# A change to a kernel

A Trainium2 kernel in raw Bass. Each change is traced through the code before it is run; then its result is given, and at the end why.

## The inputs

From the reference program:

~~~python
D_MODEL = 1024
BATCH = 1
SEQ = 512
DEPTH = 1
DEC_BATCH = 8
DEC_SEQ = 4
PAST_LEN = 4096
PAGE_SIZE = 128
MIX_WIDTH = D_MODEL
GROUP_W = MIX_WIDTH // 4
D_FF = 2816
NORM_EPS = 1e-6
A_CONV = 3
A_COLS = 3 * GROUP_W
B_CONV = 31
B_LN_EPS = 1e-5
B_COLS = 2 * GROUP_W
C_HEAD = 64
C_HEADS = GROUP_W // C_HEAD
C_DECAY_LORA = 32
C_A_LORA = 32
C_V_LORA = 16
C_G_LORA = 64
C_GN_EPS = 64e-5
C_COLS = 3 * GROUP_W + C_DECAY_LORA + C_A_LORA + C_G_LORA
POOL_WINDOWS = (2, 4, 8, 16)
POOL_GROUPS = len(POOL_WINDOWS)
POOL_GW = GROUP_W // POOL_GROUPS
POOL_BUF = max(POOL_WINDOWS) - 1
D_COLS = GROUP_W
IN_COLS = A_COLS + B_COLS + C_COLS + D_COLS
kernel_name = 'hymba_style_conv_rwkv7_pool_macaron_decoder_step'
~~~

The reference program's inputs, by name, type and shape:

~~~text
x_prompt: float32 [1, 512, 1024]
x_sample: float32 [8, 4, 1024]
state_conv_a: float32 [1, 8, 2, 256]
state_conv_b: float32 [1, 8, 30, 256]
state_shift_c: float32 [1, 8, 896]
state_wkv_c: float32 [1, 8, 4, 64, 64]
state_pool_d: float32 [1, 8, 15, 256]
ffn1_pre_g: float32 [1, 1024]
ffn1_post_g: float32 [1, 1024]
ffn1_w_gate: float32 [1, 1024, 2816]
ffn1_w_up: float32 [1, 1024, 2816]
ffn1_w_down: float32 [1, 2816, 1024]
mix_pre_g: float32 [1, 1024]
mix_post_g: float32 [1, 1024]
w_in: float32 [1, 1024, 2432]
w_out: float32 [1, 1024, 1024]
a_conv_w: float32 [1, 3, 256]
b_conv_w: float32 [1, 31, 256]
b_conv_b: float32 [1, 256]
b_ln_g: float32 [1, 256]
b_ln_b: float32 [1, 256]
c_mu: float32 [1, 896]
c_w0: float32 [1, 256]
c_w2: float32 [1, 32, 256]
c_a0: float32 [1, 256]
c_a2: float32 [1, 32, 256]
c_g2: float32 [1, 64, 256]
c_v0: float32 [0, 256]
c_v1: float32 [0, 256, 16]
c_v2: float32 [0, 16, 256]
c_k_k: float32 [1, 256]
c_k_a: float32 [1, 256]
c_r_k: float32 [1, 4, 64]
c_ln_g: float32 [1, 256]
c_ln_b: float32 [1, 256]
d_w: float32 [1, 4, 64, 64]
d_scale: float32 [1, 256]
ffn2_pre_g: float32 [1, 1024]
ffn2_post_g: float32 [1, 1024]
ffn2_w_gate: float32 [1, 1024, 2816]
ffn2_w_up: float32 [1, 1024, 2816]
ffn2_w_down: float32 [1, 2816, 1024]
~~~

## The kernel

This version passes the check below. Parts that the changes do not touch are left out, as marked.

~~~python
import numpy as np
from contextlib import ExitStack
import concourse.bass as bass
from concourse import mybir
F32 = mybir.dt.float32
F32R = mybir.dt.float32r
ALU = mybir.AluOpType
ACT = mybir.ActivationFunctionType
MUL, ADD, SUB = ALU.mult, ALU.add, ALU.subtract
P = 128
D = 1024
KD = D // P
NP_, NB, NT = 512, 8, 4
# ... lines 14 to 81 left out
def program(nc, a, o):
    with ExitStack() as ctx:
        sems = {}
        def S(name):
            if name not in sems:
                sems[name] = ctx.enter_context(nc.semaphore(name))
            return sems[name]
# ... lines 89 to 173 left out
        s0t = at("wkv", "s0t", [2, NB, C])
# ... lines 175 to 191 left out
        ps = ctx.enter_context(nc.psum_tensor("ps", [P, 8, 512], F32))
# ... lines 193 to 208 left out
        def load(sp, u0, i, s, src, k):
            sp.wait_ge(S("w_lo"), i * 4 + (u0 + s + 1))
            sp.dma_start(raw[:, s % RAW, 0:k, :].rearrange("p k n -> p (k n)"), src).then_inc(S(f"w_full{s % RAW}"), 16)
        def split_hi(act, u0, i, s, k, skip=0):
            loads = (u0 + s) // RAW + 1 - (SKIP % RAW == s % RAW and u0 + s > SKIP)
            act.wait_ge(S(f"w_full{s % RAW}"), i * 32 + 16 * loads)
            act.wait_ge(S("unit_done"), i * 4 + (u0 + s + 1))
            act.activation(wh[:, s % 4, 0:k, :], raw[:, s % RAW, 0:k, :], ACT.Copy
                           ).then_inc(S("w_hi"), 1 + skip)
        def split_lo(dve, u0, i, s, k, skip=0):
            dve.wait_ge(S("w_hi"), i * 4 + (u0 + s + 1))
            dve.tensor_tensor(wl[:, s % 4, 0:k, :], raw[:, s % RAW, 0:k, :], wh[:, s % 4, 0:k, :].bitcast(F32), SUB
                              ).then_inc(S("w_lo"), 1 + skip)
        def split_ready(pe, u0, i, s):
            pe.wait_ge(S("w_lo"), i * 4 + (u0 + s + 1 + RAW))
        def unit_done(eng, u0, i, s):
            eng.wait_ge(S("unit_done"), i * 4 + (u0 + s + 1 + SPL))
        def product(pe, out, s, order, right_h, right_l, before=None, opens=True, closes=True, parts=(0, 1)):
# ... lines 227 to 419 left out
        def last_units_pe(pe, n, u0, first, order, right_h, right_l, free):
            for d in range(4, KD):
                split_ready(pe, u0, 0, first + d)
# ... lines 423 to 581 left out
        def ffn_sp(sp, q, u0, begun=0):
            u = u0
# ... lines 584 to 592 left out
        def ffn_pe(pe, q, u0, n):
            u, dn = u0, 0
# ... lines 595 to 678 left out
        def ffn_act(act, q, u0, n):
            u = u0
# ... lines 681 to 716 left out
        def ffn_dve(dve, q, u0, n):
            u = u0
# ... lines 719 to 729 left out
                if q and g == 0:
                    split_lo(dve, u + 4, 0, 0, KD)
                    hidden_dve(dve, q, u, 0, f0, 0)
                    for s in range(1, 2 * nf - 4):
                        split_lo(dve, u + 4, s // 4, s % 4, KD)
                        if s % 2:
                            hidden_dve(dve, q, u, s // 4, f0, 1 + s % 4 // 2)
                else:
                    hidden_dve(dve, q, u, 0, f0, 0)
                    with dve.Fori(0, nf // 2 - 1) as i:
                        for s in range(4):
                            split_lo(dve, u + 4, i, s, KD)
                            if s % 2:
                                hidden_dve(dve, q, u, i, f0, 1 + s // 2)
                u += 2 * nf
                for s in range(KD):
                    split_lo(dve, u, 0, s, nf)
                    if s == 1:
                        hidden_dve(dve, q, u - 2 * nf, 0, f0, nf - 1)
                    if s >= 2 and (g < 2 or s < 5):
                        down_dve(dve, q, u, g, s - 2, n)
                    if g == 2 and s == 6:
                        down_dve(dve, q, u, g, 3, n)
                u += KD
            squares_dve(dve, n, 3)
            def leave_half(h, d):
                if h:
                    unit_done(dve, u - KD, 0, d)
                else:
                    dve.wait_ge(S("half_done"), 4 * (n // 2) + d - 3)
                dve.wait_ge(S(f"d_out{q}"), 4 + KD + d + 1)
                c = part_of(h)
                dve.tensor_tensor(f[:, d, c], ps[:, 2 * (d - 4) + h, 0:H], f[:, d, c], ADD).then_inc(S("f_half"), 1)
            if n == 5:
                final_dve(dve, leave_half)
            else:
                hand_over_dve(dve, n, u, leave_half)
        def in_pair(m):
            return m if m < 4 else m % 2
        OUT_D, OUT_A = 5, 4
        OUT0 = NIN + 1
        def in_out(eng, m):
            eng.wait_ge(S("in_dve"), m + 1)
        def steps(t, at_, pad):
            return t[..., at_:at_ + NB * (pad + NT)].rearrange("p (b c) -> p b c", c=pad + NT)[:, :, pad:]
        def comp(t):
            return t.rearrange("p (b c) -> p b c", c=NT)
        def pieces(dst, m, at_, pad):
            src = pair(in_pair(m))
            return ((dst[:, pad:pad + H], src[:, 0], rb[:, 0:H]), (dst[:, pad + H:pad + NP_], src[:, 1, 0:HP], rb[:, H:NP_]),
                    (steps(dst, at_, pad), comp(src[:, 1, HP:H]), comp(rb[:, NP_:N])))
        class Chain:
            def __init__(self, eng, name):
                self.eng, self.name, self.n = eng, name, 0
            def __call__(self, ins):
                self.n += 1
                ins.then_inc(S(self.name), 1)
                self.eng.wait_ge(S(self.name), self.n)
        def mixer_sp(sp):
            for m in range(NIN):
                load(sp, MIX0, 0, m, a["w_in"][m], KD)
# ... lines 791 to 796 stand in the diff
                    in_out(sp, DD1)
                    ds_ = db[:, :, 527:].rearrange("p i (b c) -> p i b c", c=19)
                    for i in range(2):
                        sp.dma_start(o["o_d"][:, i, 0:15], db[:, i, 512:527]).then_inc(S("out_d"), 16)
                        sp.dma_start(o["o_d"][:, i, 15:].rearrange("p (b c) -> p b c", c=15), ds_[:, i, :, 4:]).then_inc(S("out_d"), 16)
            for m in range(4):
                load(sp, MIX0, 0, OUT0 + m, a["w_out"][m], KD)
            sp.wait_ge(S("au"), 2)
            us = ub[:, :, 514:].rearrange("p i (b c) -> p i b c", c=6)
# ... lines 806 to 812 stand in the diff
                sp.dma_start(o["o_b"][:, i, 0:30], zb[:, i, 512:542]).then_inc(S("out"), 16)
                sp.dma_start(o["o_b"][:, i, 30:].rearrange("p (b c) -> p b c", c=30), zs[:, i, :, 4:]).then_inc(S("out"), 16)
            for m in range(4, KD):
                load(sp, MIX0, 0, OUT0 + m, a["w_out"][m], KD)
            sp.wait_ge(S("c_s"), NC_)
            sp.dma_start(o["o_sp"], sfin[:]).then_inc(S("out"), 16)
            sp.wait_ge(S("q10"), 2)
            sp.dma_start(o["o_ss"], s0t[:]).then_inc(S("out"), 16)
        def tap(eng, k, p):
            w = par[:, PCOL["bw"] + 2 * k + p:PCOL["bw"] + 2 * k + p + 1]
            z1 = zb[:, p, k:k + NP_]
            y1 = yb[:, p, 0:NP_]
            if k == 0:
                return eng.tensor_scalar(y1, z1, w, par_("bb", p), MUL, ADD)
            return eng.scalar_tensor_tensor(y1, z1, w, y1, MUL, ADD)
        wide = tmp2[:, 1, 0:NB // 2 * NT * CONVB].rearrange("p (b t k) -> p b t k", b=NB // 2, k=CONVB)
        def windows(eng, n):
            if n >= 8:
                return eng.tensor_scalar(yb[:, n - 8, DT], yb[:, n - 8, DT], par_("bb", n - 8), None, ADD)
            n, what = divmod(n, 2)
            p, h = divmod(n, 2)
            if what == 0:
                z = zb[:, p, 542:].rearrange("p (b c) -> p b c", c=34)[:, 4 * h:4 * h + 4, 0:NT]
                over = bass.AP(z.tensor, z.offset, [list(d) for d in z.ap] + [[1, CONVB]])
                w = par[:, PCOL["bw"] + p:PCOL["bw"] + 2 * CONVB:2].unsqueeze(1).unsqueeze(1)
                return eng.tensor_tensor(wide, over, w.to_broadcast([P, NB // 2, NT, CONVB]), MUL)
            return eng.tensor_reduce(comp(yb[:, p, DT])[:, 4 * h:4 * h + 4], wide, mybir.AxisListType.X, ADD)
        def mixer_pool(pool):
            pool.wait_ge(S("in_sta"), 16)
            pool.wait_ge(S("n_rb"), 5)
            pool.wait_ge(S("h_x_new"), 2 * KD)
            z = lambda name, k, c: stap[:, SCOL[name]:SCOL[name] + 2 * NB * c].rearrange("p (i b c) -> p i b c", i=2, c=c)[:, k]
            pool.memset(pc[:, :, 0:1], 0.0)
            pool.tensor_copy(pc[:, :, 513:].rearrange("p i (b c) -> p i b c", c=5)[:, :, :, 0],
                             stap[:, 0:7 * NB].rearrange("p (i b) -> p i b", b=NB)).then_inc(S("pads"), 1)
            pool.memset(ub[:, :, 0:2], 0.0)
            pool.memset(zb[:, :, 0:30], 0.0)
            for i in range(2):
                pool.tensor_copy(ub[:, i, 514:].rearrange("p (b c) -> p b c", c=6)[:, :, 0:2], z("u", i, 2))
                last = pool.tensor_copy(zb[:, i, 542:].rearrange("p (b c) -> p b c", c=34)[:, :, 0:30], z("z", i, 30))
            last.then_inc(S("pads"), 1)
            in_out(pool, V1)
            s3 = so[:, 0:7 * (1 + NB)].rearrange("p (i c) -> p i c", i=7)
            pool.tensor_copy(s3[:, :, 0:1], pc[:, :, 512:513])
            pool.tensor_copy(s3[:, :, 1:], pc[:, :, 513:].rearrange("p i (b c) -> p i b c", c=5)[:, :, :, 4]).then_inc(S("so"), 1)
            pool.wait_ge(S("xm"), 7)
            pool.wait_ge(S("so"), 1)
            pool.memset(db[:, :, 0:15], 0.0)
            for i in range(2):
                last = pool.tensor_copy(db[:, i, 527:].rearrange("p (b c) -> p b c", c=19)[:, :, 0:15], z("d", i, 15))
            last.then_inc(S("pads"), 1)
            in_out(pool, DD1)
            pool.wait_ge(S("lora"), 6)
            pool.wait_ge(S("pads"), 3)
            pool.tensor_tensor(d1[:, :, 1:], db[:, :, 1:], db[:, :, :-1], ADD).then_inc(S("pool_d"), 1)
            pool.wait_ge(S("pool_d"), 1)
            pool.tensor_tensor(d2[:, :, 3:], d1[:, :, 3:], d1[:, :, 1:-2], ADD).then_inc(S("pool_d"), 1)
            pool.wait_ge(S("pool_d"), 2)
            pool.tensor_tensor(d1[:, 1, 7:], d2[:, 1, 7:], d2[:, 1, 3:-4], ADD).then_inc(S("pool_d"), 1)
            pool.wait_ge(S("pool_d"), 3)
            pool.tensor_tensor(d2[64:P, 1, 15:], d1[64:P, 1, 15:], d1[64:P, 1, 7:-8], ADD).then_inc(S("pool_d"), 1)
            do = Chain(pool, "pool_steps")
            pool.wait_ge(S("pool_d"), 4)
            pool.wait_ge(S("fac"), 2)
            pool.wait_ge(S("out_d"), OUT_D * 16)
            pool.wait_ge(S("out_a"), OUT_A * 16)
            in_out(pool, NIN - 2)
            do(pool.memset(sst[:], 0.0))
            for t in range(4):
                wkv_pool(pool, t, do)
        NSTAGE = 13
# ... lines 884 to 890 stand in the diff
                STAGES.append((t, s))
                if t < 3 and s in (8, 9):
# ... lines 893 to 899 stand in the diff
            step = BESIDE.get((t, s), "none")
            if step[0] in "qx":
                TURNS[0].append((step[0], int(step[1:])))
            if step in ("b_mean", "b_var"):
                TURNS[0].append(("b", 0 if step == "b_mean" else 1))
        TURNS[0].append(("b", 2))
        def side(name):
            return 1 if name in TURNS[1] else 0
        def bank(name, p):
            return ps[:, 2 * (1 - side(name)) + p]
        def left(pe, name, p):
            if name[0] == "r":
                pe.wait_ge(S(f"r{name[2]}"), 2 * name[1] + p + 1)
            elif name[0] == "q":
                pe.wait_ge(S(f"q{name[1]}"), p + 1)
            elif name[0] == "x":
                pe.wait_ge(S("q10"), name[1] + 1)
            else:
                pe.wait_ge(S(("b_cen", "b_dev", "b_norm")[name[1]]), (2, 1, 2)[name[1]])
        def freed(pe, name, p):
            turns = TURNS[side(name)]
            n = turns.index(name) - 1
            while n >= 0 and turns[n][0] == "x" and turns[n][1] != p:
                n -= 1
            if n >= 0:
                left(pe, turns[n], p)
        def freed_all(pe, k):
            for name in TURNS[1 - k][-2:]:
                for p in range(2):
                    left(pe, name, p)
        def wait_job(eng, t, s, p):
            eng.wait_ge(S("job"), 2 * STAGES.index((t, s)) + p + 1)
        hp = [slice(0, 64), slice(64, P)]
        HC = "p (h c) -> p h c"
        def span(t, c):
            return slice(P * t + C * c, P * t + C * c + C)
        def keys(of, rows, p, t, c):
            return of[p][rows, 2 * P * t + P * c:2 * P * t + P * c + P]
        def rows(c):
            return hp[1 - c]
        def cols(c):
            return slice(C * (1 - c), C * (1 - c) + C)
        def wkv_pe(pe, t, s):
            tok_ = slice(P * t, P * t + P)
            def job(p):
                freed(pe, ("r", t, s), p)
                return bank(("r", t, s), p)
            for p in range(2):
                if s == 0:
                    b = job(p)
                    for c in range(2):
                        pe.transpose(b[:, P * c:P * c + P], keys(hk, slice(0, P), p, t, c), ident)
                    last = pe.transpose(b[:, 2 * P:3 * P], v[:, p, tok_], ident)
                elif s == 1:
                    continue
                elif s == 2:
                    b = job(p)
                    pe.wait_ge(S("tt1"), t + 1)
                    for h in range(2):
                        for c in range(2):
                            last = pe.matmul(b[hp[c], C * h:C * h + C], tt_[hp[c], t % 2, p, 1, h], ident[hp[c], C * c:C * c + C],
# ... lines 961 to 984 left out
                            last = pe.matmul(b[h][:, at_:at_ + P].rearrange("p (a n) -> p a n", a=2), keys(sk, hp[h], p, t, c),
                                             ar[hp[h], p, :, span(t, c)], start=True, stop=True)
                last.then_inc(S("job"), 2)
            if (t, s) == (1, 4):
                in_out(pe, NIN - 1)
            if s == 4:
                if t >= 2:
                    pe.wait_ge(S("c_u"), 2 * (t - 2) + 2)
                for p in range(2):
                    pe.wait_ge(S("ak"), 2 * t + 2)
                    pe.wait_ge(S("r0"), 2 * t + p + 1)
                    for h in range(2):
                        k = P * p + C * h
                        for c in range(2):
                            last = pe.matmul(ps[rows(c), 4 + t % 2, k:k + C], akb[hp[c], p, h], bv[hp[c], t % 2, p, 2, C * h:C * h + C],
                                             start=k == 0, stop=t == 0, skip_group_check=True)
                if t == 0:
                    last.then_inc(S("c_injob"), 1)
        def chain_pe(pe, t, hop):
            if hop == "none":
                return
            k = t % 2
            if hop in ("in0", "in1"):
                c = int(hop[2])
                ch = 2 * t + c
                if ch:
                    pe.wait_ge(S("c_s"), ch)
                    for p in range(2):
                        last = pe.matmul(ps[rows(c), 4 + k, P * p:P * p + P], ar[:, p, 0, span(t, c)], sst[:, (ch - 1) % 2, p],
                                         start=False, stop=True, skip_group_check=True)
                    last.then_inc(S("c_injob"), 1)
                    pe.wait_ge(S("dg"), 2 * t + c)
                    for p in range(2):
                        pe.matmul(ps[:, 6, P * p:P * p + P], dg[:, p, c], sst[:, (ch - 1) % 2, p], start=p == 0, stop=False,
                                  skip_group_check=True)
                if c == 1:
                    out_pe(pe, t, 0)
            elif hop in ("u0", "u1"):
                c = int(hop[1])
                pe.wait_ge(S("c_in"), 2 * t + c + 1)
                for p in range(2):
                    pe.wait_ge(S("r12"), 2 * t + p + 1)
                    for h in range(2):
                        q = P * p + C * h
                        last = pe.matmul(ps[rows(c), 4 + k, 256 + q:256 + q + C], tf[rows(c), p, h],
                                         rhs[rows(c), p, C * h:C * h + C], start=True, stop=True)
                last.then_inc(S("c_ujob"), 1)
            elif hop in ("s0", "s1"):
                c = int(hop[1])
                ch = 2 * t + c
                pe.wait_ge(S("uv"), t + 1)
                pe.wait_ge(S("c_u"), ch + 1)
                for p in range(2):
                    last = pe.matmul(ps[:, 6, P * p:P * p + P], bv[:, k, p, c], uv[:, k, p, c], start=ch == 0 and p == 0, stop=True,
                                     skip_group_check=True)
                last.then_inc(S("c_sjob"), 1)
            else:
                out_pe(pe, t, 1)
        def out_pe(pe, t, c):
            ch, k = 2 * t + c, t % 2
            if c == 0 and t:
# ... lines 1046 to 1051 stand in the diff
                    pe.matmul(ps[:, 7, own], sst[:, (ch - 1) % 2, p], ar[:, p, 1, span(t, c)], start=p + c == 0, stop=False,
                              skip_group_check=True)
                for h in range(2):
                    last = pe.matmul(ps[hp[h], 7, own], uv[:, k, p, c, C * h:C * h + C], rbk[:, k, p, h, cols(c)],
                                     start=ch == 0 and p == 0, stop=True, skip_group_check=True)
            if c == 1:
                last.then_inc(S("c_yjob"), 1)
        def wkv_act(act, t, s):
            def done(p):
                wait_job(act, t, s, p)
                return bank(("r", t, s), p)
            for p in range(2):
                if s == 0:
                    act.activation(bv[:, t % 2, p].rearrange("p a b -> p (a b)"), done(p)[:, 0:3 * P], ACT.Copy).then_inc(S("r0"), 1)
                if s == 2:
                    act.activation(tt_[:, t % 2, p, 0], done(p)[:, 0:P].rearrange(HC, h=2), ACT.Copy).then_inc(S("r2"), 1)
                if s in (4, 6, 8, 10):
                    act.activation(tt_[:, t % 2, p].rearrange("p k h c -> p (k h c)"), done(p)[:, 0:2 * P], ACT.Copy).then_inc(S(f"r{s}"), 1)
                if s == 12:
                    act.activation(tf[:, p], done(p)[:, P:2 * P].rearrange(HC, h=2), ACT.Copy).then_inc(S("r12"), 1)
        yc = ar[:, :, 0, :]
        def chain_act(act, t, hop):
            k = t % 2
            two = "p (a b) -> p a b"
            if hop in ("in0", "in1"):
                c = int(hop[2])
                act.wait_ge(S("c_injob"), 2 * t + c + 1)
                act.activation(rhs[rows(c)], ps[rows(c), 4 + k, 0:256].rearrange(two, a=2), ACT.Copy).then_inc(S("c_in"), 1)
# ... lines 1080 to 1085 stand in the diff
                act.wait_ge(S("c_sjob"), ch + 1)
                act.wait_ge(S("pool_steps"), 1)
                for h in range(2):
                    dst = sst[hp[h], ch % 2, :, C * h:C * h + C] if ch < NC_ - 1 else sfin[hp[h]]
                    last = act.activation(dst, ps[hp[h], 6, 0:256].rearrange(two, a=2)[:, :, C * h:C * h + C], ACT.Copy)
                last.then_inc(S("c_s"), 1)
            if hop == "y":
                act.wait_ge(S("c_yjob"), t + 1)
                act.activation(yc[:, :, P * t:P * t + P], ps[:, 7, 0:256].rearrange(two, a=2), ACT.Copy).then_inc(S("y_out"), 1)
        def wkv_pool(pool, t, do):
            for s in range(NSTAGE):
                if s == 0:
                    pool.wait_ge(S("r0"), 2 * t + 2)
                    do(pool.tensor_copy(uv[0:64, t % 2, :, 0], bv[0:64, t % 2, :, 2]))
                    do(pool.tensor_copy(uv[64:P, t % 2, :, 1], bv[64:P, t % 2, :, 2]))
                    pool.sem_inc(S("uv"), 1)
                q_pool(pool, BESIDE.get((t, s), "none"), do)
            for c in range(2):
                if t or c:
                    if t:
                        pool.wait_ge(S("c_s"), 2 * t)
                    for p in range(2):
                        do(pool.tensor_scalar(dg[:, p, c], ident, pend[:, p, 2 * t + c:2 * t + c + 1], None, MUL))
                    pool.sem_inc(S("dg"), 1)
        def wkv_dve(dve, t, s, fill):
            def done(p):
                wait_job(dve, t, s, p)
                return bank(("r", t, s), p)
            def scores(u):
                return ps[:, 2:4].rearrange("p h (i c w k) -> p h i c w k", i=2, c=2, w=2)
            def own(u, c, kind):
                return scores(u)[hp[c if kind == "b" else 1 - c], :, :, c, 0]
            hik = "p i h k -> p h i k"
            strict = C_("mask", C).unsqueeze(1).unsqueeze(1)
            if s == 1:
                wait_job(dve, t, s, 1)
                for c in range(2):
                    dve.tensor_tensor(nib[hp[c], t % 2].rearrange(hik), own(t, c, "b"), strict[hp[c]].to_broadcast([64, 2, 2, C]), MUL
                                      ).then_inc(S("near"), 1)
                four = nib[:, t % 2].rearrange("p i h k -> p (i h) k")
                dve.wait_ge(S("near"), 3 * t + 2)
                dve.tensor_tensor(four, four, C_("idc", C).unsqueeze(1).to_broadcast([P, 4, C]), ADD).then_inc(S("near"), 1)
                dve.wait_ge(S("near"), 3 * t + 3)
                dve.tensor_tensor(tt_[:, t % 2, :, 1], nib[:, t % 2], C_("lev", C).unsqueeze(1).unsqueeze(1).to_broadcast([P, 2, 2, C]), MUL
                                  ).then_inc(S("tt1"), 1)
            elif s % 2:
                l = s // 2
                for p in range(2):
                    dve.tensor_tensor(xx[:, p], done(p)[:, 0:P].rearrange(HC, h=2),
                                      C_("lev", C, l * C).unsqueeze(1).to_broadcast([P, 2, C]), MUL).then_inc(S(f"r{s}"), 1)
            if (t, s) == (0, 1) or s == 11 and t < 3:
                u = t if s == 1 else t + 1
                for c in range(2):
                    r = hp[1 - c]
                    dve.tensor_tensor(akb[r].rearrange(hik), own(u, c, "k"), strict[r].to_broadcast([64, 2, 2, C]), MUL).then_inc(S("ak"), 1)
                upto = C_("mask", P, C).rearrange(HC, h=2).unsqueeze(1).to_broadcast([P, 2, 2, C])
                for h in range(2):
                    dve.tensor_tensor(rbk[:, u % 2, :, h].rearrange("p i (c k) -> p i c k", c=2), scores(u)[:, h, :, :, 1], upto, MUL
                                      ).then_inc(S("r1"), 1)
            if s % 2 and (s > 1 or t == 0):
                fill(FILL[(t, s)])
        DT = slice(NP_, N)
# ... lines 1148 to 1152 left out
        def q_pe(pe, step):
# ... lines 1154 to 1157 left out
            for p in range(2):
# ... lines 1159 to 1172 left out
                if step == "q3":
                    b = job(3, p)
                    pe.wait_ge(S("in_s0"), 16)
                    for h in range(2):
                        for n in range(NB):
                            own = slice(NP_ + NT * n, NP_ + NT * n + NT)
                            last = pe.matmul(b[hp[h], 0:2 * NS].rearrange("p (k t) -> p k t", k=2)[:, :, NT * n:NT * n + NT],
                                             s0t[hp[h], p, n], ar[hp[h], p, :, own], start=True, stop=True)
# ... lines 1181 to 1233 left out
            if step == "b_mean":
# ... lines 1235 to 1243 left out
                last.then_inc(S("b_mean"), 1)
            if step == "b_var":
# ... lines 1246 to 1252 left out
            if step == "b_root":
# ... lines 1254 to 1260 left out
        def q_act(act, step):
# ... lines 1262 to 1265 left out
            if step == "y0":
# ... lines 1267 to 1269 left out
            if step in ("y0", "y1", "y2", "y3"):
# ... lines 1271 to 1273 left out
            for p in range(2):
# ... lines 1275 to 1290 left out
                if step == "b_mean":
                    act.wait_ge(S("b_cen"), p + 1)
                    act.activation(tmp2[:, p], yb[:, p], ACT.Square).then_inc(S("b_sq"), 1)
            if step == "b_var":
# ... lines 1295 to 1311 left out
        def q_dve(dve, step):
            if step in ("y0", "y1", "y2", "y3"):
# ... lines 1314 to 1316 left out
            for p in range(2):
# ... lines 1318 to 1345 left out
                if step == ("x0", "x1")[p]:
                    wait_q(dve, 10, p)
                    for n in range(NB):
                        last = dve.scalar_tensor_tensor(s0t[:, p, n], s0t[:, p, n], pend[:, p, NC_ + n:NC_ + n + 1],
                                                        bank(("x", p), p)[:, C * n:C * n + C], MUL, ADD)
                    last.then_inc(S("q10"), 1)
            if step == "b_root":
# ... lines 1353 to 1357 left out
            if step == "b_mean":
                dve.wait_ge(S("b_mean"), 1)
                for p in range(2):
                    dve.scalar_tensor_tensor(halves(yb[:, p]), pair(1 - side(("b", 0))), -1.0 / G, halves(yb[:, p]), MUL, ADD).then_inc(S("b_cen"), 1)
            if step == "b_var":
# ... lines 1363 to 1372 left out
        def mixer_pe(pe):
# ... lines 1374 to 1389 left out
            ramp_pe(pe, 1, MIX0)
            for m in range(4, NIN):
                split_ready(pe, MIX0, 0, m)
                if m == NIN - 1:
                    pe.wait_ge(S("d_out_y"), 2)
                    product(pe, last_column, m % 4, range(2, 6), xh, xl, closes=False)
                    continue
                in_out(pe, {4: 0, 5: 1}.get(m, m - 2))
                if m == NIN - 2:
                    product(pe, pair(in_pair(m)), m % 4, range(4), xh, xl, closes=False)
                    d_map_pe()
                    product(pe, pair(in_pair(m)), m % 4, range(4, KD), xh, xl, opens=False).then_inc(S("unit_done"), 1)
                    continue
                product(pe, pair(in_pair(m)), m % 4, range(KD), xh, xl).then_inc(S("unit_done"), 1)
                if m in (4, 5, 6):
                    rows = (slice(0, 32), slice(32, 64), slice(64, P))[m - 4]
                    in_out(pe, 3)
                    for p in range(2):
                        pe.wait_ge(S("lo2"), 1)
                        if m > 4:
                            pe.wait_ge(S("lora_out"), 2 * (m - 4) - 1 + p)
                        for n in range(2):
                            last = pe.matmul((A, B)[p][:, n], lora_w[rows, P * p:P * p + P],
                                             (lo if m == 5 else lo2)[rows, n * H:n * H + H], start=True, stop=True)
                        last.then_inc(S("lora"), 1)
                if m == 7:
                    pe.wait_ge(S("lora_out"), 5)
                    pe.wait_ge(S("kk_sq"), 2)
                    for p in range(2):
                        for t in range(5):
                            c = (p * 5 + t) * 2
                            last = pe.matmul(ps[:, 4, c:c + 2], kt[:, p, tok(t)], hsel, start=True, stop=True)
                    last.then_inc(S("kk_sum"), 1)
                if m == 8:
                    pe.wait_ge(S("kk_rec"), 1)
                    pe.wait_ge(S("lora_out"), 6)
                    for p in range(2):
                        spread_pe(pe, 4 + 2 * p, 5 + 2 * p, p).then_inc(S("kk_spread"), 1)
                if m == 10:
                    for p in range(2):
                        pe.wait_ge(S("kk"), p + 1)
                        pe.wait_ge(S("rk"), p + 1)
                        for n in range(2):
                            last = pe.matmul((A, B)[p][:, n], hb, bo[:, p, n * H:n * H + H], start=True, stop=True)
                        last.then_inc(S("bo_sum"), 1)
            in_out(pe, NIN - 2)
            pe.wait_ge(S("fac"), 2)
            for t, s in STAGES:
                wkv_pe(pe, t, s)
                last_column_pe(t, s)
                if t:
                    chain_pe(pe, t - 1, HOPS.get(s, "none"))
                q_pe(pe, BESIDE.get((t, s), "none"))
            ad, b_, late = Y_ORDER[:4], Y_ORDER[4:6], Y_ORDER[6:]
            def y_ready(j):
                pe.wait_ge(S("y_lo"), Y_ORDER.index(j) + 1)
            def part(m, order):
                product(pe, pair(m), (OUT0 + m) % 4, order, xh, xl, y_ready, opens=order[0] == Y_ORDER[0], closes=False)
            chain_pe(pe, 3, "in0")
            freed_all(pe, 0)
# ... lines 1450 to 1464 stand in the diff
            pe.wait_ge(S("y_out"), 4)
            pe.wait_ge(S("q9"), 2)
            for p in range(2):
                for n in range(2):
                    last = pe.matmul(pair(2 + p)[:, n], hb, yc[:, p, n * H:n * H + H], start=True, stop=True)
                last.then_inc(S("c_mean"), 1)
            part(1, ad[1:4])
            pe.wait_ge(S("c_sq"), 2)
            for p in range(2):
                for t in range(5):
                    c = (p * 5 + t) * 2
                    last = pe.matmul(ps[:, 4, c:c + 2], kt[:, p, tok(t)], hsel, start=True, stop=True)
            last.then_inc(S("c_sum"), 1)
            part(0, b_[0:1])
            pe.wait_ge(S("c_rec"), 1)
            for p in range(2):
                spread_pe(pe, 4 + 2 * p, 5 + 2 * p, p).then_inc(S("c_spread"), 1)
            part(0, b_[1:2])
            part(1, b_)
            for m in range(2):
                product(pe, pair(m), (OUT0 + m) % 4, late, xh, xl, y_ready, opens=False).then_inc(S("unit_done"), 1)
            for m in range(2, 4):
                split_ready(pe, MIX0, 0, OUT0 + m)
                product(pe, pair(m), (OUT0 + m) % 4, Y_ORDER, xh, xl).then_inc(S("unit_done"), 1)
            def out_free(m):
                pe.wait_ge(S("o_out"), m - 3)
            last_units_pe(pe, 3, MIX0, OUT0, Y_ORDER, xh, xl, out_free)
        def spread_pe(pe, big, small, p):
            for t in range(5):
                out, right = (ps[:, big, tok(t)], ident) if t < 4 else (ps[:, small, 0:NS], ident[:, P - NS:P])
                for h in range(2):
                    c = (p * 5 + t) * 2 + h
                    last = pe.matmul(out[C * h:C * h + C], st[:, 2, c:c + 1].to_broadcast([P, C]), right, start=True, stop=True)
            return last
        def mixer_act(act):
            for m in range(3, NIN + 2):
                if m == 3:
                    split_hi(act, MIX0, 0, 4, KD)
                    split_hi(act, MIX0, 0, 5, KD)
                if m >= 6:
                    split_hi(act, MIX0, 0, m if m < NIN else m + 1, KD, skip=m == NIN - 1)
                if m - 2 in (BG0, BG1):
                    in_out(act, m - 2)
                    act.activation(yb[:, m - 2 - BG0], yb[:, m - 2 - BG0], ACT.Sigmoid).then_inc(S("b_gate"), 1)
                if m == NIN - 1:
                    for p in range(2):
                        act.wait_ge(S("d_map"), p + 1)
                        act.activation(halves(yd[:, p]), pair(2 + p), ACT.Copy, scale=par_("ds", p)).then_inc(S("d_out_y"), 1)
                if m == 3:
                    act.wait_ge(S("xm"), 1)
                    act.activation(lo2[0:32], lo[0:32], ACT.Tanh)
                    act.activation(lo2[64:P], lo[64:P], ACT.Sigmoid).then_inc(S("lo2"), 1)
                if m == 5:
                    for p in range(2):
                        act.wait_ge(S("lora"), p + 1)
                        act.activation(halves(bt[:, p]), pair(2 + p), ACT.Sigmoid, bias=par_("w0", p)).then_inc(S("lora_out"), 1)
                if m == 6:
                    for p in range(2):
                        act.wait_ge(S("lora"), 2 + p + 1)
                        act.activation(halves(bh[:, p]), pair(2 + p), ACT.Sigmoid, bias=par_("a0", p)).then_inc(S("lora_out"), 1)
                if m == 7:
                    for p in range(2):
                        act.wait_ge(S("lora"), 4 + p + 1)
                        act.activation(halves(gg[:, p]), pair(2 + p), ACT.Copy).then_inc(S("lora_out"), 1)
                    for p in range(2):
                        act.wait_ge(S("kkraw"), p + 1)
                        act.activation(kt[:, p], ar[:, p, 0], ACT.Square).then_inc(S("kk_sq"), 1)
                if m == 8:
                    act.wait_ge(S("kk_max"), 1)
                    act.activation(st[:, 1, 0:20], st[:, 0, 0:20], ACT.Sqrt).then_inc(S("kk_root"), 1)
                if m in (9, 10):
                    p = m - 9
                    act.wait_ge(S("dsum"), p + 1)
                    act.activation(pend[:, p, 0:NC_], ll[:, p, 0:NP_].rearrange("p (k c) -> p k c", c=C)[:, :, C - 1], ACT.Exp, scale=-CD)
                    act.activation(pend[:, p, NC_:], comp(ll[:, p, DT])[:, :, NT - 1], ACT.Exp, scale=-CD)
                    act.activation(kt[:, p], ll[:, p], ACT.Exp, scale=CD)
                    act.activation(bt[:, p], bt[:, p], ACT.Exp, scale=-CD)
                    act.activation(kh[:, p], kh[:, p], ACT.Exp, scale=-CD).then_inc(S("exps"), 1)
                    act.wait_ge(S("exps"), 2 * p + 1)
                    act.activation(ll[:, p], ll[:, p], ACT.Exp, scale=-CD).then_inc(S("exps"), 1)
            act.wait_ge(S("out_d"), OUT_D * 16)
            act.wait_ge(S("diff"), 2)
            for t, s in STAGES:
                wkv_act(act, t, s)
# ... lines 1549 to 1555 stand in the diff
                act.wait_ge(S("c_cen"), p + 1)
                act.activation(kt[:, p], yc[:, p], ACT.Square).then_inc(S("c_sq"), 1)
            act.wait_ge(S("c_sum"), 1)
            act.activation(st[:, 1, 0:20], ps[:, 4, 0:20], ACT.Sqrt, scale=1.0 / C, bias=C_("eps", 1, 2)).then_inc(S("c_root"), 1)
            for n in (4, 5):
                act.wait_ge(S("b_y"), n - 3)
                split_y_hi(act, n)
            for p in range(2):
                act.wait_ge(S("c_y"), p + 1)
                split_y_hi(act, 6 + p)
            for m in range(4):
                if m == 2:
                    split_hi(act, MIX0, 0, OUT0 + 4 + m, KD)
                act.wait_ge(S("o_out"), m + 1)
                squares_act(act, 3, m, f[:, m], par_("g3", m))
                if m != 2:
                    split_hi(act, MIX0, 0, OUT0 + 4 + m, KD)
        def mixer_dve(dve):
            do = Chain(dve, "dve_steps")
            do(dve.tensor_scalar(onemka[:], par[:, PCOL["ka"]:PCOL["ka"] + 2], -1.0, 1.0, MUL, ADD))
            taps = 0
            TAPS = [(k, p) for k in range(CONVB) for p in range(2)]
            for n in range(10):
                TAPS.insert(2 * CONVB - 9 + 2 * n, (n, None))
            def fill(count):
                nonlocal taps
                for _ in range(count):
                    if taps < len(TAPS):
                        k, p = TAPS[taps]
                        if p is None:
                            if k:
                                dve.wait_ge(S("wide"), k)
                            windows(dve, k).then_inc(S("wide"), 1)
                            taps += 1
                            continue
                        if k == 0:
                            dve.wait_ge(S("glu"), p + 1)
                        else:
                            dve.wait_ge(S(f"taps{p}"), k)
                        tap(dve, k, p).then_inc(S(f"taps{p}"), 1)
                        taps += 1
            def shifted(n):
                j, w = C_TILE[n], n % 2
                dst = {LORA: lo, K0: kp[:, 0], K1: kp[:, 1], R0: ar[:, 0, 1], R1: ar[:, 1, 1], V0: v[:, 0], V1: v[:, 1]}[n]
                row, t_ = pc[:, j], tmp2[:, w]
                four = row[:, 513:].rearrange("p (b c) -> p b c", c=5)
                in_out(dve, n)
                dve.wait_ge(S("pads"), 1)
                if n >= 2:
                    dve.wait_ge(S("xm"), n - 1)
                dve.tensor_tensor(t_[:, 0:NP_], row[:, 0:NP_], row[:, 1:513], SUB)
                do(dve.tensor_tensor(comp(t_[:, DT]), four[:, :, 0:4], four[:, :, 1:5], SUB))
                mu = par_("mu", j)
                dve.scalar_tensor_tensor(dst[:, 0:NP_], t_[:, 0:NP_], mu, row[:, 1:513], MUL, ADD)
                dve.scalar_tensor_tensor(comp(dst[:, DT]), comp(t_[:, DT]), mu, four[:, :, 1:5], MUL, ADD).then_inc(S("xm"), 1)
            def pool_means():
                dve.wait_ge(S("pool_d"), 4)
                for g in range(4):
                    i, rows = g // 2, slice(64 * (g % 2), 64 * (g % 2) + 64)
                    s_ = (d1, d2)[g % 2][rows, i]
                    z, w = db[rows, i], con[rows, CCOL["wcol"] + i:CCOL["wcol"] + i + 1]
# ... lines 1617 to 1653 left out
            for m in range(2, NIN + 2):
# ... lines 1655 to 1677 left out
                if n in (AH0, AH1):
# ... lines 1679 to 1681 left out
                    u1, u2 = ub[:, i, 0:514], ub[:, i, 514:].rearrange("p (b c) -> p b c", c=6)
                    for k in range(3):
                        w = par[:, PCOL["aw"] + 2 * k + i:PCOL["aw"] + 2 * k + i + 1]
                        y1, y2 = ya[:, i, 0:NP_], comp(ya[:, i, DT])
                        if k == 0:
                            dve.tensor_scalar(y1, u1[:, k:k + NP_], w, None, MUL)
                            do(dve.tensor_scalar(y2, u2[:, :, k:k + NT], w, None, MUL))
                        else:
                            dve.scalar_tensor_tensor(y1, u1[:, k:k + NP_], w, y1, MUL, ADD)
                            do(dve.scalar_tensor_tensor(y2, u2[:, :, k:k + NT], w, y2, MUL, ADD))
# ... lines 1692 to 1755 left out
            q_dve(dve, "b_root")
# ... lines 1757 to 1866 left out
def pack(inp):
# ... lines 1868 to 1898 left out
    out["s0"] = np.ascontiguousarray(w.transpose(2, 4, 1, 0, 3).reshape(P, 2, NB, C))
# ... lines 1900 to 1910 left out
    sp = r["o_sp"].reshape(2, C, 2, C).transpose(2, 0, 3, 1).reshape(1, 1, 4, C, C)
# ... lines 1912 to 1925 left out
~~~

## The check

Each version is built for the chip and then run in the instruction-level simulator with its race detector on. The run must end, and the outputs must be finite and agree with the reference within bounds. A version can fail by a data race, a semaphore race, a deadlock, NaN or inf, wrong values, a read of memory that it has not written, or a refusal by the build. The simulator fills memory that was never written with NaN and refuses most reads of bytes that still belong to an earlier tile. The race detector takes semaphore waits and drains, with what follows from them, as order. Queue order serves between TensorE's matmuls and transposes, except in the row-tile case below; on another engine it does not order a compute instruction's write after an earlier compute instruction's read, whatever the distance. It also counts as data races, when nothing orders them, two engines on one PSUM bank and 32-partition quadrant, reads included; two matmuls from different row tiles of one tiling mode into one bank and quadrant; and two Pool instructions in which different Q7 cores both read or both write the same 16 partitions, the cores being counted from each operand's start partition. A wait on an engine's compute instruction covers its earlier compute instructions. Most reads of SBUF or PSUM bytes last written under another tensor's name are refused, padding included.

## Change 1, to the kernel above

~~~diff
--- before.py
+++ after.py
@@ -791,6 +791,8 @@
                 if m == 3:
                     sp.wait_ge(S("n_sum"), 5)
                     sp.dma_start(stap[:], a["sta"]).then_inc(S("in_sta"), 16)
+                if m == 11:
+                    sp.dma_start(s0t[:], a["s0"]).then_inc(S("in_s0"), 16)
                 if m == DD1 + 4:
                     sp.wait_ge(S("so"), 1)
                     sp.dma_start(o["o_shift"], so[:, 0:7 * (1 + NB)].rearrange("p (i c) -> p i c", i=7)).then_inc(S("out_d"), 16)
@@ -806,7 +808,6 @@
             for i in range(2):
                 sp.dma_start(o["o_a"][:, i, 0:2], ub[:, i, 512:514]).then_inc(S("out_a"), 16)
                 sp.dma_start(o["o_a"][:, i, 2:].rearrange("p (b c) -> p b c", c=2), us[:, i, :, 4:]).then_inc(S("out_a"), 16)
-            sp.dma_start(s0t[:], a["s0"]).then_inc(S("in_s0"), 16)
             sp.wait_ge(S("glu"), 2)
             zs = zb[:, :, 542:].rearrange("p i (b c) -> p i b c", c=34)
             for i in range(2):
@@ -884,7 +885,7 @@
         HOPS = {2: "in0", 3: "u0", 4: "s0", 5: "in1", 6: "u1", 7: "s1", 8: "y"}
         BESIDE = {(0, 2): "q0", (0, 3): "q1", (0, 4): "q2", (0, 5): "q3", (0, 6): "q4", (0, 7): "q5", (0, 12): "q6",
                   (1, 2): "q7", (1, 4): "q8", (1, 6): "q9", (1, 7): "w2", (2, 2): "w3", (2, 3): "x0", (2, 5): "x1",
-                  (2, 4): "y0", (2, 6): "y1", (3, 3): "y2", (3, 5): "y3", (3, 11): "b_mean", (3, 12): "b_var"}
+                  (2, 4): "y0", (2, 6): "y1", (3, 3): "y2", (3, 5): "y3", (3, 9): "b_mean", (3, 11): "b_var"}
         STAGES = [(0, 0), (0, 1)]
         for t in range(4):
             for s in range(2, NSTAGE):
@@ -893,7 +894,7 @@
                     STAGES.append((t + 1, s - 8))
         FILL = {(0, 1): 4}
         for t in range(4):
-            FILL.update({(t, s): n for s, n in zip((3, 5, 7, 9, 11), (3, 3, 3, 2, 3) if t < 3 else (4, 3, 3, 3, 0))})
+            FILL.update({(t, s): n for s, n in zip((3, 5, 7, 9, 11), ((3, 3, 3, 2, 3), (4, 4, 3, 2, 3), (4, 4, 3, 2, 3), (3, 3, 3, 0, 0))[t])})
         TURNS = [[], []]
         for t, s in STAGES:
             TURNS[s >= 2].append(("r", t, s))
@@ -1046,6 +1047,8 @@
                 pe.wait_ge(S("y_out"), t)
             if c == 0:
                 pe.wait_ge(S("r1"), 2 * t + 2)
+            else:
+                pe.wait_ge(S("c_u"), ch + 1)
             for p in range(2):
                 own = slice(P * p + C * c, P * p + C * c + C)
                 if ch:
@@ -1080,6 +1083,8 @@
             if hop in ("u0", "u1"):
                 c = int(hop[1])
                 act.wait_ge(S("c_ujob"), 2 * t + c + 1)
+                if t + c == 0:
+                    act.wait_ge(S("out_a"), OUT_A * 16)
                 act.activation(uv[rows(c), k, :, c], ps[rows(c), 4 + k, 256:512].rearrange(two, a=2), ACT.Copy).then_inc(S("c_u"), 1)
             if hop in ("s0", "s1"):
                 ch = 2 * t + int(hop[1])
@@ -1450,15 +1455,15 @@
             split_ready(pe, MIX0, 0, OUT0)
             part(0, ad[0:1])
             chain_pe(pe, 3, "u0")
+            q_pe(pe, "b_root")
             part(0, ad[1:2])
             chain_pe(pe, 3, "s0")
             part(0, ad[2:3])
             chain_pe(pe, 3, "in1")
             part(0, ad[3:4])
             chain_pe(pe, 3, "u1")
-            q_pe(pe, "b_root")
+            chain_pe(pe, 3, "y")
             chain_pe(pe, 3, "s1")
-            chain_pe(pe, 3, "y")
             freed_all(pe, 1)
             split_ready(pe, MIX0, 0, OUT0 + 1)
             part(1, ad[0:1])
@@ -1549,7 +1554,7 @@
                 if t:
                     chain_act(act, t - 1, HOPS.get(s, "none"))
                 q_act(act, BESIDE.get((t, s), "none"))
-            for hop in ("in0", "u0", "s0", "in1", "u1", "s1", "y"):
+            for hop in ("in0", "u0", "s0", "in1", "u1", "y", "s1"):
                 chain_act(act, 3, hop)
             q_act(act, "b_silu")
             for p in range(2):
~~~

### Trace

1. The diff, in order.
 - SP: the `s0t` load (`in_s0`) moves from after the `out_a` stores to iteration m == 11 of the input loop.
 - `BESIDE`: `b_mean` moves from (3,11) to (3,9), `b_var` from (3,12) to (3,11). These use banks 2 and 3, `yb`, `tmp2`.
 - `FILL`: new tap counts per token block.
 - `out_pe`, c == 1: new wait `c_u >= ch + 1`.
 - `chain_act`, hop u0 of t = 0: new wait `out_a >= 64`, before a write of `uv`.
 - PE tail: `b_root` goes from after u1 to after u0, and `y` goes before `s1`. Banks 4 to 7 and 2, 3; `c_yjob`, `c_sjob`.
 - ACT tail: `y` goes before `s1`. Bank 7 read, bank 6 read, `y_out`, `c_s`.

2. The `s0t` load. `load(sp, MIX0, 0, 11, ...)` first waits `w_lo >= MIX0 + 12`, then the DMA into `s0t` is issued. Its first reader is `q3`, which waits `in_s0 >= 16`; the first write is in `x0`/`x1`, later on. `in_s0` still has one increment. What shares bytes with `s0t` in the region "wkv" is set in lines left out, so an older tenant at m == 11 cannot be tested.

3. Did the old place of that load order anything else? PE waited `in_s0` at (0,5) behind the `out_a` stores, and ACT's `uv` write of hop u0 follows PE work after that. The Trainium skill's DMA page says completion is not FIFO per issuing engine, so such order is safer taken from the stores' own semaphore. The new ACT wait names it: OUT_A = 4, 4 * 16 = 64, and the loop over i issues 2 * 2 = 4 stores of 16 each. Can it hang? The stores wait on `au` and on loads of OUT0 to OUT0+3. ACT's hop s0 of t = 0 already needs `pool_steps >= 1`, and Pool increments that only after `out_a >= 64`. The same stores were therefore already needed one hop later. The printed lines show no ACT increment in hop u0 that the stores need (`c_u` feeds only PE waits), so no cycle appears.

4. `FILL`. Old sum: 4 + 14 + 14 + 14 + 13 = 59, all by (3,9). New sum: 4 + 14 + 16 + 16 + 9 = 59, all by (3,7). `TAPS` holds 62 + 10 = 72 entries; the other 13 would be filled in lines left out, unchanged. PE's `b_mean` moved two stages earlier and the last tap moved two stages earlier too. With 13 done beforehand, the first window (index 53) is met at count 55, stage (2,5), where it was (2,7). It writes `wide`, in `tmp2[:, 1]`. Whether y0 or another q step uses `tmp2` stands in lines left out. Between windows, `dve.wait_ge(S("wide"), k)` orders the reuse.

5. `b_mean` at (3,9). `TURNS[0]` ends with ("r",3,1), b0, b1, b2 in both versions, because (3,1) is placed after (2,9). `freed` for b0 thus waits `r1 >= 7` for p = 0 and 8 for p = 1. Those come from `rbk` operations for u = 3 at stage (2,11) on VectorE, with the `akb` reads of the same banks before them; a wait covers the earlier ones. The b0 write of banks 2 and 3 is ordered. ACT's Square waits `b_cen`, which waits PE's `b_mean`, which comes after the taps. For `b_var` at (3,11), `freed` waits `b_cen >= 2`, produced by VectorE after (3,9) without need of later PE work. No circle.

6. PE's new wait in `out_pe`. For t = 3, c = 1: ch = 7, so `c_u >= 8`. ACT gives increment 8 in hop u1, which is before `y` in its new list. The right half reads `uv[:, 1, p, 1]`, of which partitions 0-63 are written there. The left operand `sst[:, 6 % 2]` was written by ch = 6; PE waited `c_s >= 7` in hop in1. For t < 3 the order s1 (stage 7), then y (stage 8), stands, and s1 already waited the same value. The output of `y` is complete and correctly fed.

7. ACT's tail: u1, then y, then s1. `y` waits `c_yjob >= 4`, which PE issues before its s1; s1 waits `c_sjob >= 8`, which PE issues next. No deadlock. `y` writes `yc`, which is `ar[:, :, 0, :]`; PE's s1 reads only `bv` and `uv`, so these bytes are not disturbed.

8. Who relied on s1 preceding y on ACT? The s1 hop for ch = 7 reads bank 6: `act.activation(dst, ps[hp[h], 6, 0:256]...)`, into `sfin`, and then increments `c_s` to 8. Formerly PE's `pe.wait_ge(S("y_out"), 4)` covered that read, being a wait on a later ACT instruction. Now `y_out` reaches 4 before s1's read is even issued. What does PE do after that wait?
   - `pe.wait_ge(S("q9"), 2)`, a step from (1,6), far earlier.
   - `for p ...: pe.matmul(pair(2 + p)[:, n], hb, yc[...], start=True, stop=True)`.
   
   Which banks are these? `bank(("b", 0), p)` is `ps[:, 2 * (1 - 0) + p]`, banks 2 and 3, and VectorE reads that result as `pair(1 - side(...))` = `pair(1)`. So `pair(n)` is banks 2n and 2n+1, and `pair(3)` is banks 6 and 7. The spread for the same p = 1 uses `4 + 2 * p, 5 + 2 * p` = 6 and 7, which fits. So the matmul with p = 1, n = 0 writes bank 6 in all quadrants.

9. Does another PE wait between close it?
   - `freed_all(pe, 1)` takes b1 and b2: `b_dev >= 1` and `b_norm >= 2`. The defining lines are left out. `q_dve(dve, "b_root")` is the VectorE step paired with PE's b2, so `b_norm` most naturally comes from VectorE; PE's `b_root` now runs even before its own hop s0. ACT's `b_silu` stands behind s1, and would close the gap only if it produced `b_norm`.
   - `split_ready(pe, MIX0, 0, OUT0 + 1)`: the ACT halves of OUT0 = 20 and 21 are made at m = 19 and 20 of the input loop, before the stages.
   - `part(1, ad[0:1])` waits `y_lo` for the first piece, from y0 at (2,4).
   - `c_s >= NC_` is waited on by SP only. PE's last `c_s` wait is 7.
   - `c_sq >= 2`, which does lie after s1 on ACT, is waited on only after the `c_mean` matmuls. It guards the spreads, not this write.
   
   Nothing printed orders ACT's read of bank 6 before PE's write. The PSUM page of the Trainium skill says two engines on one bank and quadrant at once is a collision, and the detector counts the unordered pair as a race.

10. PE's early `b_root`. It writes banks 2 and 3, whose earlier user b1 is waited on by turn order; `part(0)` works in banks 0 and 1. It needs `b_var` results, one stage after which the loop ends. Its own waits are left out, but none of the PE hops s0, in1 or u1, which it now precedes, feeds the b statistics in the printed lines.

11. Weighing. Steps 3 to 7 close, save for what the missing layouts could hold (steps 2 and 4). Step 8 leaves the final state read of bank 6 by ACT and the `c_mean` matmul into `pair(3)` unordered: the swap of `y` and `s1` took away the cover that `y_out` gave. A hidden ACT source of `b_norm` is the only escape. The forecast is a data race on bank 6.

Verdict before the run: it fails with a data race (chance of passing: 14 in 100).

### Result

The version failed with a data race.

~~~text
PsumBankConflict: PSUM bank conflict (core 0): Activation READ(ps) and the earlier PE WRITE(ps) both use PSUM bank 6, partitions 0-31, and nothing orders them: the earlier instruction is PE instruction #4996 and engine Activation is only synchronized with PE instructions through #4987.
Prior Instruction I-4781 :  PE Matmult out=[dt.float32@ps_set+3072:[[4096, 128], [1, 272]]] in=[dt.float32@ar_58_set+1088:[[2176, 128], [1, 272]], dt.float32@con_set+256:[[1741, 128], [1, 128]]] start_tensor_calc=True stop_tensor_calc=True tile_size=(128, 128) tile_position=(0, 0) 
Current Instruction I-7842 : ACT Activation wait:S[pool_steps]>=1 out=[dt.float32@sfin_84_set:[[128, 64], [1, 128]]] in=[dt.float32@ps_set+3072:[[4096, 64], [128, 2], [1, 64]], 0, 1, 0] func=ActivationFunctionType.Copy 
~~~

## Trying a fix

Steps 8 and 9 found this fault. PE #4996 is the `c_mean` matmul for p = 1, n = 0 into bank 6; Activation's unordered read feeds `sfin` in the last `s1`. `c_s >= NC_` before those matmuls restores the order that the swap removed.

~~~diff
--- before.py
+++ after.py
@@ -1469,4 +1469,5 @@
             part(1, ad[0:1])
             pe.wait_ge(S("y_out"), 4)
+            pe.wait_ge(S("c_s"), NC_)
             pe.wait_ge(S("q9"), 2)
             for p in range(2):
~~~

The eighth increment of `c_s` comes from the last of the two ACT reads of bank 6, so both end before the `c_mean` matmuls. ACT needs only `c_sjob >= 8` there, which PE issues before this wait, so no deadlock arises, and the count of 8 is reached exactly. The `y`, then `s1` order stays. The remaining risk is a second fault, in left-out lines, that the run had not yet reached. Chance of passing: 88 in 100.

The patched version passed the check.

The run confirms that waiting for `c_s >= NC_` closes the conflict and that no second fault lay behind it; the patched version was not run on a chip. The patch cures the fault and keeps `y` before `s1`. The last `s1` on ACT also waits for `pool_steps >= 1`, so `c_sjob >= 8` is not its only need; its hop s0 of t = 0 had already passed that wait. The `c_mean` matmuls again come after `s1`, as before the change, and the p = 0 ones, in banks 4 and 5, wait too. A wait under p = 1 would suffice by the printed lines, but was not run.

## Why change 1 failed

The case turns on the check's rule "A wait on an engine's compute instruction covers its earlier compute instructions": it never covers later ones. Before the change, `y` followed `s1` on ACT, so `y_out` also protected the final state read.

A chip would be exposed too. The Trainium skill's PSUM page says a TensorE write beside a ScalarE read in one bank and quadrant raises `PSUM_COLLISION` and mostly gives the reader wrong data. A read that comes later still would copy the mean product into `o_sp`. Not run.

The trace in hindsight. The forecast was right, and by the real cause. Steps 8 and 9 decided it. The recounts hold: 59 taps in both `FILL` tables, the first window (index 53, so the 54th entry) in stage (2,5), which ends at count 55, `c_u >= 8`, `c_sjob >= 8`. Step 4 assumed 13 entries filled in left-out lines. Step 8 inferred that `pair(3)` is banks 6 and 7, and the message's `ps_set+3072` confirms bank 6. Step 9 left the source of `b_norm` open; the message settles that no wait there orders the pair. Steps 2 and 10 rested on left-out lines, and the patched version passes with the early `s0t` load and the early `b_root`.

To carry over. When two instructions on one engine are swapped, list every wait on the semaphore of the one that used to be later, and check whether that wait also protected the memory the other reads or writes, here a PSUM bank that TensorE reuses next.
